# A change to a kernel

A Trainium2 kernel in raw Bass for eight cores. Each change is traced through the code before it is run; then its result is given, and at the end why.

## The inputs

From the reference program:

~~~python
D_MODEL = 1024
BATCH = 8
SEQ = 2048
DEPTH = 2
Q_BLOCK = 128
A_HEADS = 8
A_HEAD_DIM = D_MODEL // 16
A_WIDTH = A_HEADS * A_HEAD_DIM
POOL_WINDOWS = (2, 4, 8, 16)
POOL_GROUPS = len(POOL_WINDOWS)
POOL_WIDTH = D_MODEL // 4
POOL_GROUP_DIM = POOL_WIDTH // POOL_GROUPS
CONV_WIDTH = D_MODEL // 4
CONV_K = 3
N_BRANCH = 3
MIX_WIDTH = A_WIDTH + POOL_WIDTH + CONV_WIDTH
D_FF = 4 * D_MODEL
RMS_EPS = 1e-6
NEG_INF = -1e30
IN_COLS = 3 * A_WIDTH + A_HEADS + POOL_WIDTH + 3 * CONV_WIDTH + N_BRANCH * D_MODEL
def setup_inputs(seed: int = 0) -> dict:
    key = jax.random.key(seed)
    ks = jax.random.split(key, 20)
    def nrm(k, shape, std):
        return jax.random.normal(k, shape, jnp.float32) * std
    d = D_MODEL
    branch_row_scale = jnp.concatenate([
        jnp.full((A_WIDTH,), A_WIDTH ** -0.5, jnp.float32),
        jnp.full((POOL_WIDTH,), POOL_WIDTH ** -0.5, jnp.float32),
        jnp.full((CONV_WIDTH,), CONV_WIDTH ** -0.5, jnp.float32)])
    return {
        'x': nrm(ks[0], (BATCH, SEQ, d), 1.0),
        'c': nrm(ks[1], (BATCH, d), 1.0),
        'w_ada': nrm(ks[2], (DEPTH, d, 6 * d), 0.5 * d ** -0.5),
        'b_ada': nrm(ks[3], (DEPTH, 6 * d), 0.02),
        'g_mix_pre': 1.0 + nrm(ks[4], (DEPTH, d), 0.05),
        'g_mix_post': 1.0 + nrm(ks[5], (DEPTH, d), 0.05),
        'g_ff_pre': 1.0 + nrm(ks[6], (DEPTH, d), 0.05),
        'g_ff_post': 1.0 + nrm(ks[7], (DEPTH, d), 0.05),
        'w_in': nrm(ks[8], (DEPTH, d, IN_COLS), d ** -0.5),
        'b_f': 3.0 + nrm(ks[9], (DEPTH, A_HEADS), 0.1),
        'w_pool': nrm(ks[10], (DEPTH, POOL_GROUPS, POOL_GROUP_DIM, POOL_GROUP_DIM), POOL_GROUP_DIM ** -0.5),
        'pool_scale': 1.0 + nrm(ks[11], (DEPTH, POOL_WIDTH), 0.1),
        'conv_w': nrm(ks[12], (DEPTH, CONV_K, CONV_WIDTH), CONV_K ** -0.5),
        'w_branch': nrm(ks[13], (DEPTH, MIX_WIDTH, d), 1.0) * branch_row_scale[None, :, None],
        'w_out': nrm(ks[14], (DEPTH, d, d), d ** -0.5),
        'w_ff1': nrm(ks[15], (DEPTH, d, D_FF), d ** -0.5),
        'w_ff2': nrm(ks[16], (DEPTH, D_FF, d), D_FF ** -0.5),
    }
~~~

## The kernel

This version passes the check below. Parts that the changes do not touch are left out, as marked.

~~~python
import numpy as np
from contextlib import ExitStack
import concourse.bass as bass
import concourse.mybir as mybir
from concourse.bass_utils import run_bass_kernel_spmd
F32 = mybir.dt.float32
BF16 = mybir.dt.bfloat16
AF = mybir.ActivationFunctionType
ALU = mybir.AluOpType
D = 1024
S = 2048
KD = 8
TT = 512
NT = 4
DEPTH = 2
# ... lines 16 to 30 left out
class Sig:
    def __init__(self, sem):
        self.sem = sem
        self.n = 0
        self.at = {}
        self.counting = True
    def mark(self, key, by=1):
        self.n += by
        if self.counting:
            self.at[key] = self.n
        return by
    def __getitem__(self, key):
        return self.at.get(key, 1) if self.counting else self.at[key]
    def start(self):
        self.n = 0
        self.counting = False
class Idle:
    def wait_ge(self, sem, value):
        return self
    def then_inc(self, sem, by):
        return self
# ... lines 52 to 55 left out
class Banks:
    def __init__(self, full, free):
        self.full = full
# ... lines 59 to 69 left out
    def at(self, key):
        return self.bank.get(key, 0)
    def filled(self, key):
        return self.full[self.bank.get(key, 0)], self.number.get(key, 1)
# ... lines 74 to 106 left out
def fill_plan(l):
    quota, ends = [], []
    for part, gs in enumerate(((0,), (1,), (2, 3))):
        items = fill_items(l, part)
        steps = sum(1 for g, _, _ in STEPS if g in gs)
        total = sum(COST[i[0]] for i in items)
        done, at, left = 0, 0, list(items)
        for n in range(steps):
            target = total * (n + 1) // steps
            quota.append(target - done)
            done = target
            here = []
            while left and at + COST[left[0][0]] <= done:
                at += COST[left[0][0]]
                here.append(left.pop(0))
            ends.append(here)
    return quota, ends
PLAN = [fill_plan(l) for l in range(DEPTH)]
U_F1 = (32, 112)
U_F2 = (96, 176)
U_QKV = (192, 204)
U_END = 216
RES_AT = {("mix", 0): (11, 1), ("mix", 1): (19, 1), ("mix", 2): (35, .75), ("mix", 3): (46, .75),
# ... lines 130 to 135 stand in the diff
           ("f1", 0): 21, ("f1", 1): 30, ("f1", 2): 48, ("f1", 3): 60,
           ("f4", 0): 112, ("f4", 1): 115, ("f4", 2): 192, ("f4", 3): 194,
           ("p1", 0): 126, ("p1", 1): 139, ("p1", 2): 204, ("p1", 3): 214}
MULT_AT = {("f1", 0): (27, 2), ("f1", 1): (31, 2), ("f1", 2): (56, 1.25), ("f1", 3): (62, 1.25),
           ("p1", 0): (134, 1.25), ("p1", 1): (140, 1.25), ("p1", 2): (209, 2), ("p1", 3): (215, 8)}
MODU_AT = {("f1", 0): (28, 2), ("f1", 1): (32, 2), ("f1", 2): (57, 1.25), ("f1", 3): (63, 1.25),
           ("p1", 0): (135, 1.25), ("p1", 1): (141, 1.25), ("p1", 2): (210, 2), ("p1", 3): (215, 8)}
SQX_START = {("p1", 1): (192, 2), ("p1", 2): (200, 2), ("p1", 3): (207, 2)}
STAT_START = {("p1", 1): 197, ("p1", 2): 205, ("p1", 3): 212}
RSTD_START = {("p1", 1): 198, ("p1", 2): 206, ("p1", 3): 213}
MULT_START = {("p1", 1): (198, 4), ("p1", 2): (206, 4), ("p1", 3): (213, 4)}
MODU_START = {("p1", 1): (199, 3), ("p1", 2): (206, 3), ("p1", 3): (213, 4)}
def chunks_at(table, u):
    return [(what, t, k) for (what, t), (u0, rate) in table.items() for k in range(KD) if u0 + int(k / rate) == u]
def tiles_at(table, u):
# ... lines 151 to 166 stand in the diff
        out += [("v", l), ("k", l), ("q", l)]
        out += [("p2", l, c) for c in range(2)]
        out += [("p4", l, c) for c in range(KD)]
        out += [("p5", l, h) for h in range(2)]
        for hf in range(2):
            out += [("f2", l, hf, g) for g in range(8)]
            out += [("f3", l, hf, c) for c in range(KD)]
    return out
RING_ORDER = ring_order()
RING_NO = {key: n for n, key in enumerate(RING_ORDER)}
def build_nc():
    nc = bass.Bass("TRN2", target_bir_lowering=False, dynamic_dma_scratch_size=8192)
    xT_d = nc.dram_tensor("xT", [NT, 128, KD, TT], F32, kind="ExternalInput").ap()
    cT_d = nc.dram_tensor("cT", [128, KD], F32, kind="ExternalInput").ap()
    vecs_d = nc.dram_tensor("vecs", [DEPTH, 128, NV], F32, kind="ExternalInput").ap()
    cons_d = nc.dram_tensor("cons", [128, NCON_D], F32, kind="ExternalInput").ap()
    w_ada_d = nc.dram_tensor("w_ada", [DEPTH, D, 6 * D], F32, kind="ExternalInput").ap()
    w_in_d = nc.dram_tensor("w_in", [DEPTH, D, IN_COLS], F32, kind="ExternalInput").ap()
    w_pool_d = nc.dram_tensor("w_pool", [DEPTH, 4, 64, 64], F32, kind="ExternalInput").ap()
    w_br_d = nc.dram_tensor("w_branch", [DEPTH, D, D], F32, kind="ExternalInput").ap()
# ... lines 187 to 191 left out
    xff_d = nc.dram_tensor("xff", [NT, 128, KD, TT], F32, kind="Internal").ap()
    with ExitStack() as st:
        def sb(name, shape, dt):
            return st.enter_context(nc.sbuf_tensor(name, shape, dt))
        def sem(name):
            return st.enter_context(nc.semaphore(name))
        H = sb("H", [128, NT, KD, TT], BF16)
# ... lines 199 to 206 left out
        ones_bf = sb("ones_bf", [128, 128], BF16)
# ... lines 208 to 219 left out
        bias_sb = sb("bias_sb", [128, NT, 8, 16], F32)
# ... lines 221 to 224 left out
        sqy = sb("sqy", [128, 3, TT], BF16)
        sqx = sb("sqx", [128, KD, TT], BF16)
        ps = [st.enter_context(nc.psum_tensor("ps%d" % i, [128, TT], F32)) for i in range(8)]
# ... lines 228 to 247 left out
        V_sb = view(M, 32 * K1, 24 * K1, BF16).rearrange("p (a b c) -> p a b c", a=16, b=4)
        qo_m = view(M, 56 * K1, 8 * K1, BF16).rearrange("p (t c n) -> p t c n", t=2, c=4)
        qo_x = view(X, 16 * K1, 8 * K1, BF16).rearrange("p (t c n) -> p t c n", t=2, c=4)
        PT = view(X, 24 * K1, 8 * K1, BF16).rearrange("p (n t) -> p n t", n=8)
        def q_odd(t):
            return qo_m[:, t, :, :] if t < 2 else qo_x[:, t - 2, :, :]
# ... lines 254 to 259 stand in the diff
            at = (16 + 2 * kc, 2 * (kc - 16), 2 * kc)[0 if kc < 16 else 1 if kc < 24 else 2]
            return view(M, (at + tl) * K1, K1, BF16)
        def x_of(l, what, t):
            if what == "mix" and t >= 2:
                return mx2 if t == 2 else mx3
            if what == "p1" and l == 0 and t >= 2:
                return ysl[:, t - 2, :, :]
            return xsl[:, t % 2, :, :]
        def mod_slot(l, g):
            if l == 0 and g < 4:
                return view(M, g * 8 * K1, 8 * K1, BF16).rearrange("p (k n) -> p k n", k=KD)
            if MODS.index((l, g)) % 2 == 1:
                return sqx[:]
# ... lines 273 to 277 left out
        banks = Banks([sem("bank%d_full" % i) for i in range(8)], [sem("bank%d_free" % i) for i in range(8)])
# ... lines 279 to 283 left out
        vec_in = [Sig(sem("vec%d_in" % l)) for l in range(DEPTH)]
# ... lines 285 to 292 left out
        sqy_ready = Sig(sem("sqy_ready"))
        sqx_ready = Sig(sem("sqx_ready"))
# ... lines 295 to 305 left out
        bias_ready = Sig(sem("bias_ready"))
# ... lines 307 to 309 left out
        conv_ready = Sig(sem("conv_ready"))
        mean_ready = Sig(sem("mean_ready"))
        term_ready = Sig(sem("term_ready"))
        merged_ready = Sig(sem("merged_ready"))
        a_ready = Sig(sem("a_ready"))
        vones_ready = Sig(sem("vones_ready"))
# ... lines 316 to 327 stand in the diff
            return ysl[:, t % 2, :, :]
        def tables(l):
            if l < 0:
                return {}, SQX_START, STAT_START, RSTD_START, MULT_START, MODU_START
            every = RES_AT, SQX_AT, STAT_AT, RSTD_AT, MULT_AT, MODU_AT
            if l < DEPTH - 1:
                return every
            return tuple({key: at for key, at in table.items()
                          if key[0] != "p1" and key not in (("ff", 2), ("ff", 3), ("f4", 2), ("f4", 3))}
                         for table in every)
        def tensor_program(e):
            turn = [0]
            def open_bank(key, b):
                before = banks.take(key, b)
                if before > 0:
                    e.wait_ge(banks.free[b], before)
                return ps[b], banks.full[b]
# ... lines 345 to 348 left out
            def ring_slot(key):
                n = RING_NO[key]
                if n not in arrived:
                    arrived.add(n)
                    e.wait_ge(ring_in[n % RING].sem, ring_in[n % RING][n])
                return n % RING
            def modulation(l, g):
# ... lines 356 to 361 left out
                out, full = open_bank(("mod", l, g), 7)
                for jj in range(4):
                    for k in range(KD):
                        mm = e.matmul(out[:, jj:jj + 1], lhsT=w[:, k, jj * 128:(jj + 1) * 128],
                                      rhs=sc_bf[:, k:k + 1], start=k == 0, stop=k == KD - 1)
                        if (jj, k) == (3, KD - 1):
                            mm.then_inc(full, 1)
                        if k % 2 == 1:
# ... lines 370 to 390 stand in the diff
                        e.wait_ge(wf_in.sem, wf_in[l])
                    e.wait_ge(h_ready.sem, h_ready[l, "p1", t, KD - 1])
                    open_bank(("f", l, t), fbank)
                s = ring_slot(("v", l))
                out, full = pick(("v", l, t, i))
                for k in range(KD):
                    lhs = H[:, t, k, i * 128:(i + 1) * 128]
                    mv = e.matmul(out[:], lhsT=lhs, rhs=k8(s)[:, k, :], start=k == 0, stop=k == KD - 1)
                    if k == KD - 1:
                        mv.then_inc(full, 1)
                    mf = e.matmul(ps[fbank][:, i * 8:(i + 1) * 8], lhsT=lhs, rhs=wf_bf[:, k, :],
                                  start=k == 0, stop=k == KD - 1)
                    if i == 3 and k == KD - 1:
                        mf.then_inc(banks.full[fbank], 1)
                    yield
            def cum_unit(l, t, fbank):
                out, full = open_bank(("cum", l, t), fbank)
# ... lines 408 to 412 left out
                e.matmul(out[:, 32:64], lhsT=ones_f[:], rhs=sp_t[:], start=True, stop=True).then_inc(full, 1)
                yield
            def qk_unit(l, what, t, c, pick):
                s = ring_slot((what, l))
                out, full = pick((what, l, t, c))
                for k in range(KD):
                    mm = e.matmul(out[:], lhsT=k8(s)[:, k, c * 128:(c + 1) * 128], rhs=H[:, t, k, :],
                                  start=k == 0, stop=k == KD - 1)
                    if k == KD - 1:
                        mm.then_inc(full, 1)
                    yield
            def p2_unit(l, c, t, n, pick):
                s = ring_slot(("p2", l, c))
                out, full = pick(("p2", l, c, t, n))
                for k in range(KD):
                    mm = e.matmul(out[:], lhsT=k8(s)[:, k, n * 128:(n + 1) * 128], rhs=H[:, t, k, :],
                                  start=k == 0, stop=k == KD - 1)
                    if k == KD - 1:
                        mm.then_inc(full, 1)
                    yield
            def pool_unit(l, c, t):
                out, full = open_bank(("pool", l, c, t), 7)
# ... lines 435 to 438 left out
                e.matmul(out[:], lhsT=wpool_bf[:, l * 2 + c, :], rhs=pbf[t % 2], start=True, stop=True).then_inc(full, 1)
# ... lines 440 to 459 left out
            def logits(l, n):
                g, h, j = STEPS[n]
                out, full = open_bank(("s", l, n), n % 3)
# ... lines 463 to 473 left out
                mm = e.matmul(out[:, off:TT], lhsT=kT[:, j // 4, h // 2, j % 4 * 128:(j % 4 + 1) * 128],
                              rhs=q[:, h // 2, off:TT], start=True, stop=not diag)
                if diag:
                    mm = e.matmul(out[:, off:off + 128], lhsT=ident_bf[:], rhs=mneg_bf[:], start=False, stop=True)
                mm.then_inc(full, 1)
            def mix_values(l, n):
# ... lines 480 to 487 left out
                mm = e.matmul(ps[b][:, off:TT], lhsT=V_sb[:, j, h // 2, h % 2 * 64:h % 2 * 64 + 128],
# ... lines 489 to 491 left out
            def attention(l):
                quota, _ = PLAN[l]
# ... lines 494 to 504 left out
            def gates(l, c):
                s = ring_slot(("p4", l, c))
                for t in range(NT):
                    for b in range(3):
                        out, full = next_bank(("g", l, c, t, b), 8)
                        for k in range(KD):
                            mm = e.matmul(out[:], lhsT=k8(s)[:, k, b * 128:(b + 1) * 128], rhs=H[:, t, k, :],
                                          start=k == 0, stop=k == KD - 1)
                        mm.then_inc(full, 1)
                        out, full = next_bank(("b", l, c, t, b), 8)
# ... lines 515 to 523 left out
                        for k in range(k0, k1):
                            src = qT[:, t, k, :] if k < 4 else brBC[:, t, k - 4, :]
                            mm = e.matmul(out[:], lhsT=k8(s)[:, k, 384:512], rhs=src, start=k == k0, stop=k == k1 - 1)
                        mm.then_inc(full, 1)
            def out_unit(l, t, c):
                s = ring_slot(("p5", l, c // 4))
                out, full = next_bank(("y", l, t, c), 6)
                if c == 0:
                    e.wait_ge(merged_ready.sem, merged_ready[l, KD - 1, t])
                for k in range(KD):
                    mm = e.matmul(out[:], lhsT=k8(s)[:, k, c % 4 * 128:(c % 4 + 1) * 128], rhs=merged[:, t, k, :],
                                  start=k == 0, stop=k == KD - 1)
                mm.then_inc(full, 1)
            def ff1_unit(l, hf, i):
# ... lines 538 to 541 left out
                out, full = next_bank(("f1", l, hf, i), 6)
                for k in range(KD):
                    mm = e.matmul(out[:], lhsT=k8(s)[:, k, cc * 128:(cc + 1) * 128], rhs=H[:, hf * 2 + tl, k, :],
                                  start=k == 0, stop=k == KD - 1)
                mm.then_inc(full, 1)
            def ff2_unit(l, hf, i):
                c, tl = i // 2, i % 2
                s = ring_slot(("f3", l, hf, c))
                out, full = next_bank(("y2", l, hf, c, tl), 6)
                if c == 0:
                    e.wait_ge(a_ready.sem, a_ready[l, hf, 59 + 4 * tl])
                for kc in range(32):
                    mm = e.matmul(out[:], lhsT=k32(s)[:, kc, :], rhs=aT(kc, tl), start=kc == 0, stop=kc == 31)
                mm.then_inc(full, 1)
            def qkv_unit(l, t, i):
# ... lines 557 to 560 left out
                elif i < 8:
# ... lines 562 to 566 left out
            def stretch(l, units):
                _, _, stat_at, _, _, _ = tables(l)
                for u in units:
                    if u < 32:
                        out_unit(l, u // 8, u % 8)
                    elif u >= U_QKV[0]:
                        t = (u - U_QKV[0]) // 12
                        for _ in qkv_unit(l + 1, t, (u - U_QKV[0]) % 12):
                            pass
                    else:
                        hf = 0 if u < U_F1[1] else 1
                        if u < U_F2[hf]:
# ... lines 579 to 587 stand in the diff
            for g in (2, 3, 0, 1):
                for _ in modulation(0, g):
                    pass
            e.wait_ge(const_ready.sem, const_ready["ones"])
            x_stats(0, "p1", 0)
            stretch(-1, range(U_QKV[0], U_END))
            for l in range(DEPTH):
                attention(l)
                for c in range(KD):
# ... lines 597 to 633 stand in the diff
                key = ("st", nl, what, t)
                e.wait_ge(*banks.filled(key))
                if y_side:
                    if what == "mix" and t >= 2:
                        e.wait_ge(x_ready.sem, x_ready[nl, "mix", t - 2, KD - 1])
                    elif what == "f4" and t < 2:
                        e.wait_ge(x_ready.sem, x_ready[nl, "mix", t + 2, KD - 1])
                    elif what == "f4":
                        e.wait_ge(x_ready.sem, x_ready[nl, "ff", t - 2, KD - 1])
                    elif nl > 0:
                        e.wait_ge(x_ready.sem, x_ready[nl - 1, "ff", t + 2, KD - 1])
                else:
                    if t >= 2:
                        e.wait_ge(xr_ready.sem, xr_ready[nl, what, t - 2, KD - 1])
                    elif what == "f1":
                        e.wait_ge(xr_ready.sem, xr_ready[nl, "p1", t + 2, KD - 1])
                    elif nl > 0:
                        e.wait_ge(xr_ready.sem, xr_ready[nl - 1, "f1", t + 2, KD - 1])
                if (nl, what, t) == (0, "p1", 0):
                    e.wait_ge(const_ready.sem, const_ready["eps"])
                e.activation(out=dst, in_=ps[banks.at(key)][:], func=AF.Ln, bias=eps_t[:], scale=1.0 / D).then_inc(
                    banks.release(key), 1)
                e.wait_ge(*banks.released(key))
                e.activation(out=dst, in_=dst, func=AF.Exp, scale=-0.5).then_inc(
                    rstd_ready.sem, rstd_ready.mark((nl, what, t)))
            def modulate(nl, what, t, k):
                sh0, col0 = (0, 0) if what == "p1" else (24, 16)
                if k == 0:
                    if what == "f1":
                        e.wait_ge(*banks.filled(("g", nl, KD - 1, NT - 1, 2)))
                    elif nl > 0:
                        e.wait_ge(*banks.filled(("f1", nl - 1, t // 2, 63)))
                e.wait_ge(xr_ready.sem, xr_ready[nl, what, t, k])
                e.activation(out=H[:, t, k, :], in_=xr[:, k % 2, :], func=AF.Identity,
                             bias=mod_sb[:, nl, sh0 + k:sh0 + k + 1],
                             scale=der[:, nl, col0 + k:col0 + k + 1]).then_inc(
                    h_ready.sem, h_ready.mark((nl, what, t, k)))
            def evict(key, out):
                e.wait_ge(*banks.filled(key))
                e.activation(out=out, in_=ps[banks.at(key)][:], func=AF.Copy).then_inc(banks.release(key), 1)
            def evict_v(l, t, i):
                key = ("v", l, t, i)
                e.wait_ge(*banks.filled(key))
# ... lines 677 to 686 left out
            def qkv_unit(l, t, i):
                if on_act(t, i):
# ... lines 689 to 692 left out
                    else:
                        key = ("q", l, t, i - 8)
                        e.wait_ge(*banks.filled(key))
                        e.activation(out=qT[0:64, t, i - 8, :], in_=ps[banks.at(key)][0:64, :], func=AF.Copy).then_inc(
# ... lines 697 to 701 left out
            def probabilities(l, n):
                g, h, j = STEPS[n]
                off = max(0, j * 128 - g * TT)
                if n == 0:
                    if l == 0:
                        e.wait_ge(xr_ready.sem, xr_ready[0, "p1", 1, KD - 1])
# ... lines 708 to 712 left out
                e.activation(out=PT[:, n % 8, off:TT], in_=ps[n % 3][:, off:TT], func=AF.Exp,
                             bias=bias_sb[:, g, h, j:j + 1], scale=0.125).then_inc(banks.release(("s", l, n)), 1)
            def take_sums(l, g, h):
# ... lines 716 to 723 left out
                e.wait_ge(*banks.filled(key))
                e.activation(out=xr[pr, slot, :], in_=ps[banks.at(key)][lr, :], func=AF.Copy).then_inc(
                    sums_ready.sem, sums_ready.mark((l, g, h)))
                if g == 0:
                    e.activation(out=rx[pr, slot, :], in_=ps[banks.at(key)][pr, :], func=AF.Copy).then_inc(
                        banks.release(key), 1)
            def conv_pool(l, c, t, n):
# ... lines 731 to 733 left out
                if s == 0 and n == 0:
                    if l == 0:
                        e.wait_ge(xr_ready.sem, xr_ready[0, "p1", 3, KD - 1])
                    else:
                        e.wait_ge(x_ready.sem, x_ready[l - 1, "ff", 3, KD - 1])
                        e.wait_ge(x_out[2].sem, x_out[2][l - 1, "ff"])
                        e.wait_ge(xr_ready.sem, xr_ready[l, "p1", 3, KD - 1])
                if s >= 2:
                    p, q = divmod(s - 2, 4)
                    e.wait_ge(conv_ready.sem, conv_ready[l, p, q, "conv"])
                    if n == 3:
                        e.wait_ge(mean_ready.sem, mean_ready[l, p, q])
                        e.wait_ge(win_ready.sem, win_ready[l, (s - 1) // 4, (s - 1) % 4])
                dst = {0: chs[:, s % 2, :], 2: cbs[:, s % 2, :], 3: pus[:, s % 2, 16:528]}[n]
                evict(("p2", l, c, t, n), dst)
            def pooled(l, c, t):
                key = ("pool", l, c, t)
                e.wait_ge(*banks.filled(key))
                e.activation(out=brBC[:, t, c, :], in_=ps[banks.at(key)][:], func=AF.Identity,
                             scale=vec_sb[:, l, V_PSCALE + c:V_PSCALE + c + 1]).then_inc(banks.release(key), 1)
            def attention(l):
                _, ends = PLAN[l]
# ... lines 756 to 767 left out
            def gates(l, c):
                for t in range(NT):
                    for b in range(3):
# ... lines 771 to 777 left out
                        e.wait_ge(*banks.filled(key))
                        e.activation(out=gsl[:, i % 4, :], in_=ps[banks.at(key)][:], func=AF.Sigmoid).then_inc(
                            banks.release(key), 1)
            def out_unit(l, t, c):
                if c % 2 == 1:
                    if (t, c) == (0, 1):
                        e.wait_ge(merged_ready.sem, merged_ready[l, KD - 1, NT - 1])
                    if t >= 2:
                        e.wait_ge(x_ready.sem, x_ready[l, "mix", t - 2, c])
                    evict(("y", l, t, c), y_of("mix", t)[:, c, :])
# ... lines 788 to 797 stand in the diff
                e.activation(out=relus[i % 2], in_=ps[banks.at(key)][:], func=AF.Relu).then_inc(
                    banks.release(key), 1)
            def ff2_unit(l, hf, i):
                c, tl = i // 2, i % 2
                if i == 0:
                    e.wait_ge(a_ready.sem, a_ready[l, hf, 63])
                    before = ("mix", 3) if hf == 0 else ("ff", 1)
                    e.wait_ge(x_ready.sem, x_ready[(l,) + before + (KD - 1,)])
                evict(("y2", l, hf, c, tl), y_of("f4", hf * 2 + tl)[:, c, :])
                square_y(l, "f4", hf * 2 + tl, c)
            def stretch(l, units):
                _, sqx_at, _, rstd_at, _, modu_at = tables(l)
                for u in units:
                    if u < 32:
                        out_unit(l, u // 8, u % 8)
                    elif u >= U_QKV[0]:
                        qkv_unit(l + 1, (u - U_QKV[0]) // 12, (u - U_QKV[0]) % 12)
                    else:
                        hf = 0 if u < U_F1[1] else 1
                        if u < U_F2[hf]:
                            ff1_unit(l, hf, u - U_F1[hf])
                        else:
                            ff2_unit(l, hf, u - U_F2[hf])
                    for what, t in tiles_at(rstd_at, u):
                        reciprocal_root(layer_of(what, l), what, t)
                    for what, t, k in chunks_at(sqx_at, u):
                        square_x(layer_of(what, l), what, t, k)
                    for what, t, k in chunks_at(modu_at, u):
                        modulate(layer_of(what, l), what, t, k)
# ... lines 827 to 834 left out
            for l in range(DEPTH):
# ... lines 836 to 838 left out
                last = l == DEPTH - 1
# ... lines 840 to 842 left out
        def vector_program(e):
            def modulation(l, g):
# ... lines 845 to 848 left out
                e.wait_ge(*banks.filled(key))
                e.tensor_tensor(out=ml[:, g * 4:(g + 1) * 4], in0=ps[7][:, 0:4],
                                in1=vl[:, V_BADA + g * 4:V_BADA + (g + 1) * 4], op=ALU.add).then_inc(
# ... lines 852 to 854 left out
                if g == 3:
                    e.scalar_tensor_tensor(out=dl[:, 0:8], in0=ml[:, 8:16], scalar=1.0, in1=vl[:, V_GMPRE:V_GMPRE + 8],
                                           op0=ALU.add, op1=ALU.mult).then_inc(mod_ready.sem, mod_ready.mark((l, g)))
# ... lines 858 to 860 left out
                if g == 9:
                    e.scalar_tensor_tensor(out=dl[:, 16:24], in0=ml[:, 32:40], scalar=1.0, in1=vl[:, V_GFPRE:V_GFPRE + 8],
                                           op0=ALU.add, op1=ALU.mult).then_inc(mod_ready.sem, mod_ready.mark((l, g)))
# ... lines 864 to 867 left out
            def multiply(nl, what, t, k):
                src = x_of(nl, "mix" if what == "f1" else "p1", t)
                if k == 0:
                    e.wait_ge(rstd_ready.sem, rstd_ready[nl, what, t])
# ... lines 872 to 883 left out
                    e.wait_ge(rstd_ready.sem, rstd_ready[l, "mix" if what == "mix" else "f4", t])
# ... lines 885 to 909 left out
                        e.wait_ge(h_ready.sem, h_ready[0, "p1", 1, KD - 1])
                    else:
                        e.wait_ge(x_out[3].sem, x_out[3][l - 1, "ff"])
                        e.wait_ge(h_ready.sem, h_ready[l, "p1", 3, KD - 1])
# ... lines 914 to 1044 left out
            def attention(l):
                _, ends = PLAN[l]
# ... lines 1047 to 1079 left out
            def gates(l, c):
                for t in range(NT):
                    acc = accs[:, t % 2, :]
# ... lines 1083 to 1104 left out
                        e.wait_ge(x_ready.sem, x_ready[l, "mix", t - 2, c])
# ... lines 1106 to 1112 left out
                    e.wait_ge(x_out[t].sem, x_out[t][l, "mix"])
# ... lines 1114 to 1116 left out
            def stretch(l, units):
                res_at, _, _, _, mult_at, _ = tables(l)
                for u in units:
                    if u < 32:
                        out_unit(l, u // 8, u % 8)
                    elif u >= U_QKV[0]:
                        qkv_unit(l + 1, (u - U_QKV[0]) // 12, (u - U_QKV[0]) % 12)
                    else:
                        hf = 0 if u < U_F1[1] else 1
                        if u < U_F2[hf]:
                            ff1_unit(l, hf, u - U_F1[hf])
                    for what, t, k in chunks_at(res_at, u):
                        residual(l, what, t, k)
                    for what, t, k in chunks_at(mult_at, u):
                        multiply(layer_of(what, l), what, t, k)
# ... lines 1132 to 1139 left out
            for l in range(DEPTH):
# ... lines 1141 to 1143 left out
                last = l == DEPTH - 1
# ... lines 1145 to 1148 left out
        def gpsimd_program(e):
            loaded = [0]
# ... lines 1151 to 1180 left out
            def next_weights():
                n = loaded[0]
                loaded[0] += 1
                key, s = RING_ORDER[n], n % RING
                if n >= RING:
                    e.wait_ge(*banks.filled(last_group(RING_ORDER[n - RING])))
                if key[0] == "v":
                    l = key[1]
                    if l > 0:
                        e.wait_ge(*banks.filled(("f", l - 1, 3)))
                    e.dma_start(out=wf_bf[:], in_=w_in_d[l].rearrange("(k p) n -> p k n", p=128)[:, :, C_F:C_F + 8]
                                ).then_inc(wf_in.sem, wf_in.mark(l, 16))
                for dst, src in pieces(key, s):
                    e.dma_start(out=dst, in_=src).then_inc(ring_in[s].sem, ring_in[s].mark(n, 16))
            def ada(l, g):
                return w_ada_d[l].rearrange("(k p) n -> p k n", p=128)[:, :, g * 512:(g + 1) * 512]
            def mod_weights(i):
                l, g = MODS[i]
                if i >= 2:
                    e.wait_ge(*banks.filled(("mod",) + MODS[i - 2]))
                e.dma_start(out=mod_slot(l, g), in_=ada(l, g)).then_inc(
                    mod_in[i % 2].sem, mod_in[i % 2].mark(i, 16))
            def windows(l, c, t):
# ... lines 1204 to 1209 left out
                if t == 0:
                    e.memset(pu[:, 0:16], 0.0).then_inc(win_ready.sem, win_ready.mark((l, c, t, "halo")))
                else:
                    e.tensor_copy(out=pu[:, 0:16], in_=pus[:, 1 - s % 2, 512:528]).then_inc(
                        win_ready.sem, win_ready.mark((l, c, t, "halo")))
                e.wait_ge(win_ready.sem, win_ready[l, c, t, "halo"])
                e.tensor_tensor(out=w1s[:, 1:528], in0=pu[:, 1:528], in1=pu[:, 0:527], op=ALU.add).then_inc(
                    win_ready.sem, win_ready.mark((l, c, t, 2)))
                e.wait_ge(win_ready.sem, win_ready[l, c, t, 2])
                if c == 0:
                    e.tensor_tensor(out=w2s[hi, 3:528], in0=w1s[hi, 3:528], in1=w1s[hi, 1:526], op=ALU.add).then_inc(
                        win_ready.sem, win_ready.mark((l, c, t)))
                    return
                e.tensor_tensor(out=w2s[:, 3:528], in0=w1s[:, 3:528], in1=w1s[:, 1:526], op=ALU.add).then_inc(
                    win_ready.sem, win_ready.mark((l, c, t, 4)))
                e.wait_ge(win_ready.sem, win_ready[l, c, t, 4])
                e.tensor_tensor(out=w1s[:, 7:528], in0=w2s[:, 7:528], in1=w2s[:, 3:524], op=ALU.add).then_inc(
                    win_ready.sem, win_ready.mark((l, c, t, 8)))
# ... lines 1228 to 1233 stand in the diff
                e.memset(V_sb[:, :, :, 64:128], 1.0).then_inc(vones_ready.sem, vones_ready.mark(l))
# ... lines 1235 to 1247 stand in the diff
                else:
                    e.wait_ge(xr_ready.sem, xr_ready[0, "p1", 1, KD - 1])
                e.wait_ge(qzero_ready.sem, qzero_ready[l, 1])
                e.memset(qo_x[0:64, :, :, :].rearrange("p t c n -> p (t c n)"), 0.0).then_inc(
                    qzero_ready.sem, qzero_ready.mark(l))
            def attention(l):
                _, ends = PLAN[l]
                for n in range(len(STEPS)):
                    for item in ends[n]:
                        what = item[0]
                        if what in ("v", "k", "q") and item[1:] == (3, 3):
                            next_weights()
                        elif what == "p2" and item[3] == 3:
                            if item[2] == 3:
                                next_weights()
                            windows(l, item[1], item[2])
                        elif what == "mod" and item[1] + 2 < len(MODS):
# ... lines 1265 to 1268 left out
            for _ in range(3):
                next_weights()
            e.memset(wpool_bf[:], 0.0).then_inc(wzero_ready.sem, wzero_ready.mark(0))
            value_ones(0)
            e.dma_start(out=ident_bf[:], in_=cons_d[:, CON_ID:CON_ID + 128]).then_inc(
                ident_in.sem, ident_in.mark(0, 16))
            e.dma_start(out=mneg_bf[:], in_=cons_d[:, CON_MNEG:CON_MNEG + 128]).then_inc(
                mneg_in.sem, mneg_in.mark(0, 16))
            e.wait_ge(wzero_ready.sem, wzero_ready[0])
            for l in range(DEPTH):
                for g in range(4):
# ... lines 1280 to 1297 stand in the diff
            def store(t, dst, src, key):
                e.dma_start(out=dst, in_=src).then_inc(x_out[t].sem, x_out[t].mark(key, 16))
            e.dma_start(out=c_sb[:], in_=cT_d).then_inc(c_in.sem, c_in.mark(0, 16))
            e.dma_start(out=vec_sb[:, 0, :], in_=vecs_d[0]).then_inc(vec_in[0].sem, vec_in[0].mark(0, 16))
            def first_x(t):
                for half in range(2):
                    k0 = half * 4
                    e.dma_start(out=x_of(0, "p1", t)[:, k0:k0 + 4, :], in_=xT_d[t, :, k0:k0 + 4, :]).then_inc(
# ... lines 1306 to 1313 left out
            for l in range(DEPTH):
                src = xT_d if l == 0 else xff_d
                last = l == DEPTH - 1
                if l == 0:
                    e.wait_ge(*banks.filled(("mod",) + MODS[-1]))
                else:
                    for t in range(NT):
                        e.wait_ge(x_out[t].sem, x_out[t][l - 1, "ff"])
                    e.wait_ge(xr_ready.sem, xr_ready[l, "p1", 3, KD - 1])
                e.wait_ge(mean_ready.sem, mean_ready[l, 1, 3])
                e.wait_ge(*banks.filled(("pool", l, 1, 3)))
                load(0, xsl[:, 0, :, :], src[0], (l, "mix"))
                e.wait_ge(*banks.filled(("o", l, 3, 7)))
                load(1, xsl[:, 1, :, :], src[1], (l, "mix"))
                load(3, mx3, src[3], (l, "mix"))
                e.wait_ge(*banks.filled(("b", l, KD - 1, NT - 1, 0)))
                load(2, mx2, src[2], (l, "mix"))
                for t in (2, 3):
                    e.wait_ge(x_ready.sem, x_ready[l, "mix", t, KD - 1])
                    store(t, xmix_d[l, t - 2], x_of(l, "mix", t), (l, "mix"))
                for t in range(NT):
# ... lines 1335 to 1339 left out
                    if t < 2:
                        e.wait_ge(x_out[t].sem, x_out[t][l, "ff"])
                        e.wait_ge(x_out[t + 2].sem, x_out[t + 2][l, "mix"])
                        if not last:
                            e.wait_ge(xr_ready.sem, xr_ready[l + 1, "p1", t, KD - 1])
                        load(t + 2, xsl[:, t, :, :], xmix_d[l, t], (l, "ff"))
            for t in range(NT):
                e.wait_ge(x_out[t].sem, x_out[t][DEPTH - 1, "ff"])
# ... lines 1348 to 1411 left out
~~~

## The check

Each version is built for the chip and then run in the instruction-level simulator with its race detector on. The run must end, and the outputs must be finite and agree with the reference within bounds. A version can fail by a data race, a semaphore race, a deadlock, NaN or inf, wrong values, a read of memory that it has not written, or a refusal by the build. The simulator fills memory that was never written with NaN and refuses most reads of bytes that still belong to an earlier tile. The race detector takes semaphore waits and drains, with what follows from them, as order. Queue order serves between TensorE's matmuls and transposes, except in the row-tile case below; on another engine it does not order a compute instruction's write after an earlier compute instruction's read, whatever the distance. It also counts as data races, when nothing orders them, two engines on one PSUM bank and 32-partition quadrant, reads included; two matmuls from different row tiles of one tiling mode into one bank and quadrant; and two Pool instructions in which different Q7 cores both read or both write the same 16 partitions, the cores being counted from each operand's start partition. A wait on an engine's compute instruction covers its earlier compute instructions. Most reads of SBUF or PSUM bytes last written under another tensor's name are refused, padding included.

## Change 1, to the kernel above

~~~diff
--- before.py
+++ after.py
@@ -130,6 +130,8 @@
           ("ff", 0): (113, .75), ("ff", 1): (124, .75), ("ff", 2): (193, 1), ("ff", 3): (201, 1)}
 SQX_AT = {("f1", 0): (12, 1), ("f1", 1): (21, 1), ("f1", 2): (36, .75), ("f1", 3): (48, .75),
           ("p1", 0): (114, .75), ("p1", 1): (127, .75), ("p1", 2): (194, 1), ("p1", 3): (205, 1)}
+STAT_Y_AT = {("mix", 0): 9, ("mix", 1): 17, ("mix", 2): 25, ("mix", 3): 33,
+             ("f4", 0): 111, ("f4", 1): 113, ("f4", 2): 191, ("f4", 3): 192}
 STAT_AT = {("f1", 0): 20, ("f1", 1): 29, ("f1", 2): 47, ("f1", 3): 59,
            ("p1", 0): 125, ("p1", 1): 138, ("p1", 2): 203, ("p1", 3): 213}
 RSTD_AT = {("mix", 0): 10, ("mix", 1): 18, ("mix", 2): 26, ("mix", 3): 34,
@@ -151,16 +153,13 @@
     return [key for key, at in table.items() if at == u]
 def layer_of(what, l):
     return l + 1 if what == "p1" else l
-def y_chunk_before(u):
-    if 2 <= u < 34:
-        return "mix", (u - 2) // 8, (u - 2) % 8
-    for hf in range(2):
-        v = u - 1 - U_F2[hf]
-        if 0 <= v < 15:
-            return "f4", hf * 2 + v % 2, v // 2
-        if u == (U_F1[1] + 1, U_QKV[0])[hf]:
-            return "f4", hf * 2 + 1, 7
-    return None
+def ends_weights(u):
+    if u < 32:
+        return u in (27, 31)
+    if u >= U_QKV[0]:
+        return False
+    hf = 0 if u < U_F1[1] else 1
+    return (u - U_F1[hf]) % 8 == 7 if u < U_F2[hf] else (u - U_F2[hf]) % 2 == 1
 def ring_order():
     out = []
     for l in range(DEPTH):
@@ -254,6 +253,12 @@
         merged = view(M, 16 * K1, 32 * K1, BF16).rearrange("p (t k n) -> p t k n", t=NT, k=KD)
         mx2 = view(M, 0, 16 * K1, F32).rearrange("p (k t) -> p k t", k=KD)
         mx3 = view(M, 48 * K1, 16 * K1, F32).rearrange("p (k t) -> p k t", k=KD)
+        sqy_of = (sqy[:, 0, :], sqy[:, 1, :])
+        sqx_of = (sqx[:, 0, :], sqx[:, 1, :])
+        accx = sqx[:, 2:4, :].rearrange("p n t -> p (n t)").bitcast(F32)
+        sumx = sqx[:, 4, :]
+        accy = (sqx[:, 5:7, :].rearrange("p n t -> p (n t)").bitcast(F32), bias_sb[:].rearrange("p g h j -> p (g h j)"))
+        sumy = (sqx[:, 7, :], sqy[:, 2, :])
         relus = (bias_sb[:].rearrange("p g h j -> p (g h j)"),
                  sqy[:, 0:2, :].rearrange("p n t -> p (n t)").bitcast(F32))
         def aT(kc, tl):
@@ -316,12 +321,13 @@
         qzero_ready = Sig(sem("qzero_ready"))
         wzero_ready = Sig(sem("wzero_ready"))
         win_ready = Sig(sem("win_ready"))
-        sqy_read = Sig(sem("sqy_read"))
+        accy_ready = Sig(sem("accy_ready"))
+        accx_ready = Sig(sem("accx_ready"))
         sigs = x_in + [s for pair in x_start for s in pair] + x_out + vec_in + wpool_in + ring_in + first_mod_in + mod_in + [
             cons_in, c_in, ident_in, mneg_in, wf_in, sc_ready, sqy_ready, sqx_ready, rstd_ready, h_ready,
             softplus_ready, sums_ready, att_ready, relu_ready, const_ready, mod_ready, xr_ready, yr_ready, x_ready, bias_ready,
             div_ready, conv_ready, mean_ready, term_ready, merged_ready, a_ready, vones_ready, qzero_ready, qhalf_ready, half_ready, wzero_ready,
-            win_ready, sqy_read]
+            win_ready, accy_ready, accx_ready]
         def on_act(t, i):
             return t < 2 and i % 2 == 1
         def y_of(what, t):
@@ -370,21 +376,12 @@
                             yield
             def x_stats(nl, what, t):
                 out, full = open_bank(("st", nl, what, t), 6 if what == "p1" else 7)
-                for k in range(KD):
-                    e.wait_ge(sqx_ready.sem, sqx_ready[nl, what, t, k])
-                    mm = e.matmul(out[:], lhsT=ones_bf[:], rhs=sqx[:, k, :], start=k == 0, stop=k == KD - 1)
-                mm.then_inc(full, 1)
-            def y_stats(l, what, t, k):
-                b = 6 + (t % 2 if what == "f4" else 0)
-                if k == 0:
-                    open_bank(("st", l, what, t), b)
-                e.wait_ge(sqy_ready.sem, sqy_ready[l, what, t, k])
-                n = sqy_ready.at.get((l, what, t, k), 1) - 1
-                mm = e.matmul(ps[b][:], lhsT=ones_bf[:], rhs=sqy[:, n % 3, :], start=k == 0, stop=k == KD - 1)
-                if k < KD - 1:
-                    mm.then_inc(sqy_read.sem, sqy_read.mark((l, what, t, k)))
-                else:
-                    mm.then_inc(banks.full[b], 1)
+                e.wait_ge(accx_ready.sem, accx_ready[nl, what, t, KD - 1])
+                e.matmul(out[:], lhsT=ones_bf[:], rhs=sumx, start=True, stop=True).then_inc(full, 1)
+            def y_stats(l, what, t):
+                out, full = open_bank(("st", l, what, t), 6 + (t % 2 if what == "f4" else 0))
+                e.wait_ge(accy_ready.sem, accy_ready[l, what, t, KD - 1])
+                e.matmul(out[:], lhsT=ones_bf[:], rhs=sumy[t % 2], start=True, stop=True).then_inc(full, 1)
             def v_unit(l, t, i, pick, fbank):
                 if i == 0:
                     if t == 0:
@@ -579,9 +576,9 @@
                             ff1_unit(l, hf, u - U_F1[hf])
                         else:
                             ff2_unit(l, hf, u - U_F2[hf])
-                    before = y_chunk_before(u)
-                    if before and l >= 0:
-                        y_stats(l, *before)
+                    for what, t in tiles_at(STAT_Y_AT, u):
+                        if l >= 0:
+                            y_stats(l, what, t)
                     for what, t in tiles_at(stat_at, u):
                         x_stats(layer_of(what, l), what, t)
             e.wait_ge(sc_ready.sem, sc_ready[0])
@@ -597,37 +594,44 @@
                     gates(l, c)
                 last = l == DEPTH - 1
                 stretch(l, range(0, U_QKV[0] if last else U_END))
-            y_stats(DEPTH - 1, "f4", 3, 7)
+            y_stats(DEPTH - 1, "f4", 3)
         def scalar_program(e):
-            last_x_stats = [None]
-            squared_y = []
+            last_x_tile = [None]
+            last_y_tile = [None, None]
+            squared_x = [None, None]
+            squared_y = [None, None]
+            turn_y = [1]
             def square_x(nl, what, t, k):
                 src = x_of(nl, "mix" if what == "f1" else "p1", t)
-                if k == 0:
-                    if last_x_stats[0]:
-                        e.wait_ge(*banks.filled(last_x_stats[0]))
-                    last_x_stats[0] = ("st", nl, what, t)
+                if k == 0 and last_x_tile[0]:
+                    e.wait_ge(accx_ready.sem, accx_ready[last_x_tile[0] + (KD - 1,)])
+                if k > 0:
+                    if squared_x[k % 2]:
+                        e.wait_ge(accx_ready.sem, accx_ready[squared_x[k % 2]])
+                    squared_x[k % 2] = (nl, what, t, k)
+                last_x_tile[0] = (nl, what, t)
                 if what == "f1":
                     e.wait_ge(x_ready.sem, x_ready[nl, "mix", t, k])
                 elif nl > 0:
                     e.wait_ge(x_ready.sem, x_ready[nl - 1, "ff", t, k])
                 elif k % 4 == 0:
                     e.wait_ge(x_start[t][k // 4].sem, x_start[t][k // 4][0])
-                e.activation(out=sqx[:, k, :], in_=src[:, k, :], func=AF.Square).then_inc(
+                e.activation(out=sqx_of[k % 2] if k else accx, in_=src[:, k, :], func=AF.Square).then_inc(
                     sqx_ready.sem, sqx_ready.mark((nl, what, t, k)))
             def square_y(l, what, t, k):
-                n = sqy_ready.n
-                if n >= 3:
-                    old = squared_y[n - 3]
-                    if old[3] < KD - 1:
-                        e.wait_ge(sqy_read.sem, sqy_read[old])
-                    else:
-                        e.wait_ge(*banks.filled(("st",) + old[:3]))
-                squared_y.append((l, what, t, k))
+                if k == 0:
+                    if last_y_tile[t % 2]:
+                        e.wait_ge(accy_ready.sem, accy_ready[last_y_tile[t % 2] + (KD - 1,)])
+                    last_y_tile[t % 2] = (l, what, t)
+                else:
+                    n = turn_y[0] = 1 - turn_y[0]
+                    if squared_y[n]:
+                        e.wait_ge(accy_ready.sem, accy_ready[squared_y[n]])
+                    squared_y[n] = (l, what, t, k)
                 key = ("y", l, t, k) if what == "mix" else ("y2", l, t // 2, k, t % 2)
                 e.wait_ge(*banks.released(key))
-                e.activation(out=sqy[:, n % 3, :], in_=y_of(what, t)[:, k, :], func=AF.Square).then_inc(
-                    sqy_ready.sem, sqy_ready.mark((l, what, t, k)))
+                e.activation(out=sqy_of[turn_y[0]] if k else accy[t % 2], in_=y_of(what, t)[:, k, :],
+                             func=AF.Square).then_inc(sqy_ready.sem, sqy_ready.mark((l, what, t, k)))
             def reciprocal_root(nl, what, t):
                 y_side = what in ("mix", "f4")
                 dst = (ry if y_side else rx)[:, t % 2, :]
@@ -788,10 +792,8 @@
                 square_y(l, "mix", t, c)
             def ff1_unit(l, hf, i):
                 key = ("f1", l, hf, i)
-                if i == 0:
-                    e.wait_ge(bias_ready.sem, bias_ready[l, 3])
-                elif i == 1:
-                    e.wait_ge(*banks.filled(("st", l) + (("mix", 3) if hf == 0 else ("f4", 1))))
+                if i < 2:
+                    e.wait_ge(accy_ready.sem, accy_ready[(l,) + (("mix", 3) if hf == 0 else ("f4", 1)) + (KD - 1,)])
                 else:
                     e.wait_ge(a_ready.sem, a_ready[l, hf, i - 2])
                 e.wait_ge(*banks.filled(key))
@@ -1228,6 +1230,52 @@
                 e.wait_ge(win_ready.sem, win_ready[l, c, t, 8])
                 e.tensor_tensor(out=w2s[hi, 15:528], in0=w1s[hi, 15:528], in1=w1s[hi, 7:520], op=ALU.add).then_inc(
                     win_ready.sem, win_ready.mark((l, c, t)))
+            turn_y = [1]
+            last_sum = [None, None, None]
+            def add_y(l, what, t, k):
+                if k == 0:
+                    return
+                turn_y[0] = 1 - turn_y[0]
+                acc = accy[t % 2]
+                if k == KD - 1:
+                    if last_sum[t % 2]:
+                        e.wait_ge(*banks.filled(last_sum[t % 2]))
+                    last_sum[t % 2] = ("st", l, what, t)
+                if k > 1:
+                    e.wait_ge(accy_ready.sem, accy_ready[l, what, t, k - 1])
+                e.wait_ge(sqy_ready.sem, sqy_ready[l, what, t, k])
+                e.tensor_tensor(out=sumy[t % 2] if k == KD - 1 else acc, in0=acc, in1=sqy_of[turn_y[0]],
+                                op=ALU.add).then_inc(accy_ready.sem, accy_ready.mark((l, what, t, k)))
+            def add_x(nl, what, t, k):
+                if k == 0:
+                    return
+                if k == KD - 1:
+                    if last_sum[2]:
+                        e.wait_ge(*banks.filled(last_sum[2]))
+                    last_sum[2] = ("st", nl, what, t)
+                if k > 1:
+                    e.wait_ge(accx_ready.sem, accx_ready[nl, what, t, k - 1])
+                e.wait_ge(sqx_ready.sem, sqx_ready[nl, what, t, k])
+                e.tensor_tensor(out=sumx if k == KD - 1 else accx, in0=accx, in1=sqx_of[k % 2],
+                                op=ALU.add).then_inc(accx_ready.sem, accx_ready.mark((nl, what, t, k)))
+            def stretch(l, units):
+                _, sqx_at, _, _, _, _ = tables(l)
+                for u in units:
+                    if u == U_QKV[0]:
+                        e.wait_ge(qzero_ready.sem, qzero_ready[l + 1, 1])
+                    if ends_weights(u) and loaded[0] < len(RING_ORDER):
+                        next_weights()
+                    if u < 32:
+                        add_y(l, "mix", u // 8, u % 8)
+                    elif u < U_QKV[0]:
+                        hf = 0 if u < U_F1[1] else 1
+                        if u >= U_F2[hf]:
+                            add_y(l, "f4", hf * 2 + (u - U_F2[hf]) % 2, (u - U_F2[hf]) // 2)
+                    for what, t, k in chunks_at(sqx_at, u):
+                        add_x(layer_of(what, l), what, t, k)
+                    if u == U_QKV[0] - 1 and l < DEPTH - 1:
+                        value_ones(l + 1)
+                        query_zeros(l + 1)
             def value_ones(l):
                 if l > 0:
                     e.wait_ge(*banks.filled(("y2", l - 1, 1, KD - 1, 1)))
@@ -1235,13 +1283,20 @@
             def query_zeros(l):
                 if l > 0:
                     e.wait_ge(*banks.filled(("y2", l - 1, 1, KD - 1, 1)))
+                    e.wait_ge(accx_ready.sem, accx_ready[l, "p1", 1, KD - 1])
                 else:
                     e.wait_ge(*banks.filled(("mod", 0, 1)))
+                if l > 0:
+                    e.wait_ge(accy_ready.sem, accy_ready[l - 1, "f4", 3, KD - 1])
+                if l == 0:
+                    e.wait_ge(accx_ready.sem, accx_ready[0, "p1", 0, KD - 1])
                 e.wait_ge(vones_ready.sem, vones_ready[l])
                 e.memset(qT[64:128, :, :, :].rearrange("p t c n -> p (t c n)"), 0.0).then_inc(
                     qzero_ready.sem, qzero_ready.mark((l, 0)))
                 e.memset(qo_m[0:64, :, :, :].rearrange("p t c n -> p (t c n)"), 0.0).then_inc(
                     qzero_ready.sem, qzero_ready.mark((l, 1)))
+            def late_query_zeros(l):
+                e.wait_ge(accx_ready.sem, accx_ready[l, "p1", 3, KD - 1])
                 if l > 0:
                     e.wait_ge(x_out[3].sem, x_out[3][l - 1, "ff"])
                     e.wait_ge(xr_ready.sem, xr_ready[l, "p1", 3, KD - 1])
@@ -1280,18 +1335,22 @@
                     r0 = (g % 2) * 64
                     e.dma_start(out=wpool_bf[r0:r0 + 64, l * 2 + g // 2, r0:r0 + 64], in_=w_pool_d[l, g]).then_inc(
                         wpool_in[l * 4 + g].sem, wpool_in[l * 4 + g].mark(0, 16))
+            for k in range(KD):
+                add_x(0, "p1", 0, k)
             query_zeros(0)
+            stretch(-1, range(U_QKV[0], U_END))
+            late_query_zeros(0)
             e.wait_ge(*banks.filled(("st", 0, "p1", 3)))
             for i in range(2):
                 mod_weights(i)
             for l in range(DEPTH):
                 attention(l)
-                end = RING_NO[("q", l + 1)] + 1 if l < DEPTH - 1 else len(RING_ORDER)
-                while loaded[0] < end:
+                for _ in range(KD):
                     next_weights()
-                if l < DEPTH - 1:
-                    value_ones(l + 1)
-                    query_zeros(l + 1)
+                last = l == DEPTH - 1
+                stretch(l, range(0, U_QKV[0] if last else U_END))
+                if not last:
+                    late_query_zeros(l + 1)
         def sync_program(e):
             def load(t, dst, src, key):
                 e.dma_start(out=dst, in_=src).then_inc(x_in[t].sem, x_in[t].mark(key, 16))
~~~

### Trace

1. Hunks in order.
 - `STAT_Y_AT` is added, and `ends_weights` replaces `y_chunk_before`.
 - New views: sqx rows 0-1 are `sqx_of`, 2-3 `accx`, 4 `sumx`, 5-6 `accy[0]`, 7 `sumy[0]`. `bias_sb` becomes `accy[1]`; sqy rows 0-1 are `sqy_of` and row 2 is `sumy[1]`.
 - `sqy_read` is replaced by `accy_ready` and `accx_ready`.
 - The statistics become one ones-matmul per tile, in banks 6/7.
 - `square_x` and `square_y` write accumulators and two-slot squares.
 - ACT `ff1_unit` waits on Pool instead of on `bias_ready` and the stat bank.
 - Pool gains `add_y`, `add_x` and `stretch`; `query_zeros` is split.
 - Pool's main loop issues weight loads unit by unit.

2. Shapes and legality. `accx` is 2 x 512 bf16, which is 512 fp32 per partition starting at byte 2048, so it is aligned. `bias_sb` flattens to 4*8*16 = 512 fp32. The adds are SBUF only, so Pool's lack of a PSUM port does not matter. They mix fp32 and bf16 inputs, and the last one writes bf16, which suits `ones_bf` as the other matmul operand. Rounding each partition's sum once to bf16 is about 2^-9 relative and averages over 128 partitions.

3. Do ACT and Pool agree on sqy slots? Both `turn_y` start at 1 and flip on k > 0. In mix, unit u = 1 gives slot 0, u = 2 slot 1, u = 8 (k = 0) no flip. In ff2, i = 0 and i = 1 are k = 0 for tiles 0 and 1, then i = 2 flips. Pool uses `(u - U_F2[hf]) % 2` and `// 2`, the same order as ACT's `i % 2`, `i // 2`. After 7 flips per tile both sides still match.

4. Hazards on the square slots. ACT's `squared_y[n]` waits for the add that read the slot two squares earlier. `squared_x[k % 2]` does the same: k = 3 waits for add k = 1, and k = 1 of the next tile for k = 7. For k = 1 Pool reads the accumulator that ACT wrote at k = 0, and the wait for `sqx_ready[...,1]` covers ACT's earlier write. Later adds wait for `k - 1`. Rewriting an accumulator at k = 0 waits for the previous tile's k = 7, and `sumx`/`sumy` rewrites wait for the matmul through `banks.filled(last_sum...)`.

5. Is `bias_sb` safe as `accy[1]`? The first ACT write is `square_y(l,"mix",1,0)`, with no wait of its own. The exponentials that read `bias_sb` release score banks; later PE matmuls in those banks, then `banks.released(key)` on a y bank, bring the order back to ACT. The dropped `bias_ready[l, 3]` wait must be covered by the exponentials' own wait, whose lines 708-712 are left out. In the other direction, layer 1's bias follows a `cum` matmul; a cumulative sum needs the forget logits of four `v` steps, so it comes after u = 192, where PE runs `y_stats` for ("f4",3) and waits for the last add. That orders the reuse.

6. relus. Relu 0 writes `bias_sb` and relu 1 writes sqy rows 0-1. Both now wait for the k = 7 add of ("mix",3) or ("f4",1), the last readers of both regions. Going back, ff2 i = 0 waits for `a_ready[l, hf, 63]`. Row 2 is outside relu's view.

7. Does sqx collide with the modulation slots? Odd MODS load all of sqx. The loads follow `banks.filled(("st", 0, "p1", 3))`, after the last `sumx` read and therefore after the last add. Sync waits for the last modulation before loading x, and ACT's first write to rows 5-6 at u = 0 follows a y matmul that PE issued after every modulation matmul. This closes.

8. Ring counts. Three loads come first, then five in attention (v, k, q and two p2), making 8. Eight more give 16: p4 3-7, p5 0-1 and f2 g0, indices 8-15. Stretch adds 2 (u = 27, 31), then 8+8 per half: 2 + 32 = 34, total 50. A layer has 47 entries, so 50 is exactly layer 1's v, k, q, the old `end`. Layer 1 goes 50+5+8 = 63, plus 31, stopping at 94 through the `loaded[0] <` guard. With the ring of three implied by the initial loads, u = 27 frees p5 0 and u = 39 frees f2 g0, matching the unit that has just ended. PE unit 40 needs index 16, issued at Pool u = 27, so loads stay ahead.

9. Can the new chain deadlock? The statistics sit at u = 9, 17, 25, 33, 111, 113, 191, 192; their last adds are at 7, 15, 23, 31, 110, 111, 190, 191. `next_weights` at u waits only for PE unit u. ACT at 32 waits for Pool at 31; ACT at 112 for Pool at 111. x squares end at 19, 28, 45, 57, 123, 136, 201, 212 with stats at 20, 29, 47, 59, 125, 138, 203, 213. The start stretch ends squares at 195, 203, 210 with stats at 197, 205, 212. Every dependence points to the same or an earlier unit.

10. Start-up. ACT's square k = 3 waits for Pool's add k = 1, which sits before `query_zeros(0)` and needs only squares, queued DMA issues and Pool's own earlier memset of `wpool_bf`. Pool then waits for ("mod",0,1), which PE finishes before `x_stats(0, "p1", 0)`. Is bank 7 a trap at u = 192, now opened there rather than near 178? The old code already held bank 7 across `qkv_unit` at 192, so a unit taking it would have hung then; opening later only shortens the hold.

11. Pool cores. `qT[64:128]` counts cores from partition 64, so it conflicts with full-partition adds. `query_zeros` waits for the last `accx_ready`, `accy_ready` and `vones_ready` first, and `stretch` waits for `qzero_ready[l + 1, 1]` at u = 192 before any later full add. The last `w2s[hi]` window reaches `add_y` through pooling, branch matmuls, y and `sqy_ready`. The Trainium skill's GPSIMD page says consecutive Pool instructions are no barrier between cores; these waits answer that. `qo_x[0:64]` starts at 0, so it has the same cores as the full operands.

12. Late zeros. `late_query_zeros(0)` now waits for the ("p1",3) add, so `qzero_ready[0]` comes later. Would a start-stretch q eviction need it? For layer 1 that mark already waited for the final `xr_ready`, scheduled at u = 215, while tiles 0 and 1 are evicted before; with code shared across layers those tiles cannot need it. The eviction lines are left out.

13. Weighing. No fault was met. The riskiest access is Pool and ACT using `bias_sb` as `accy[1]`; the PE wait `accy_ready[l, what, t, KD - 1]` at u = 192 closes its reuse, and `ff1_unit`'s wait closes the relu side. What remains is left-out lines about bias and q eviction. The forecast is a pass.

Verdict before the run: it passes the check (chance of passing: 83 in 100).

### Result

The version passed the check. It also gave the right result on a Trainium2 chip.

## Why change 1 passed

A near version failed with a data race:

~~~text
RaceCondition: Serialization hazard (Pool instruction with Q7 core 4 writing SBUF partitions 64-79 then Pool instruction with Q7 core 0 writing SBUF partitions 64-79): the earlier instruction is Pool instruction #31 and engine Pool is only synchronized with Pool instructions through #30 when the current instruction issues; two Q7 cores both reading, or both writing, the same 16 SBUF partitions at the same time can corrupt data and hang the Pool engine (seen on trn2 hardware). Make the Pool engine wait for the earlier instruction's completion before it issues the current one.
Earlier instruction:
[cut]
~~~

From that version to this one:

~~~diff
--- before.py
+++ after.py
@@ -1262,4 +1262,6 @@
                 _, sqx_at, _, _, _, _ = tables(l)
                 for u in units:
+                    if u == U_QKV[0]:
+                        e.wait_ge(qzero_ready.sem, qzero_ready[l + 1, 1])
                     if ends_weights(u) and loaded[0] < len(RING_ORDER):
                         next_weights()
@@ -1282,6 +1284,11 @@
                 if l > 0:
                     e.wait_ge(*banks.filled(("y2", l - 1, 1, KD - 1, 1)))
+                    e.wait_ge(accx_ready.sem, accx_ready[l, "p1", 1, KD - 1])
                 else:
                     e.wait_ge(*banks.filled(("mod", 0, 1)))
+                if l > 0:
+                    e.wait_ge(accy_ready.sem, accy_ready[l - 1, "f4", 3, KD - 1])
+                if l == 0:
+                    e.wait_ge(accx_ready.sem, accx_ready[0, "p1", 0, KD - 1])
                 e.wait_ge(vones_ready.sem, vones_ready[l])
                 e.memset(qT[64:128, :, :, :].rearrange("p t c n -> p (t c n)"), 0.0).then_inc(
@@ -1290,4 +1297,5 @@
                     qzero_ready.sem, qzero_ready.mark((l, 1)))
             def late_query_zeros(l):
+                e.wait_ge(accx_ready.sem, accx_ready[l, "p1", 3, KD - 1])
                 if l > 0:
                     e.wait_ge(x_out[3].sem, x_out[3][l - 1, "ff"])
~~~

The tightest spot is `query_zeros`. The change gives Pool full-height adds starting at partition 0, next to `e.memset(qT[64:128, ...` starting at partition 64. Cores are counted from the operand's start (settled rule), so partitions 64-79 are core 4's in an add and core 0's in the memset.

The near version has neither the `accx_ready` and `accy_ready` waits in `query_zeros` nor the `qzero_ready[l + 1, 1]` wait in `stretch`. Its message names core 4, then core 0, both writing partitions 64-79, with #31 unwaited and Pool synchronized only through #30. The pair is not printed. Likely #31 is the k = 7 add of `add_x(0, "p1", 0, k)`: each add waits for `k - 1`, so k = 6 would be #30, and `vones_ready` covers only an older memset. This version closes it with `e.wait_ge(accx_ready.sem, accx_ready[0, "p1", 0, KD - 1])`. For layer 1, the `("p1", 1)` and `("f4", 3)` waits cover the last adds, at 136 and 191.

The `qzero_ready` wait guards the other direction, memset before later adds. The Trainium skill's GPSIMD page states that consecutive Pool instructions are no barrier between cores. The old kernel had no such adds there, and `vones_ready` ordered its full-height memset.

The trace in hindsight. The forecast was right. Step 11 decided it: it found the core mismatch between `qT[64:128]` and the full-partition adds and named the waits that close it, in both directions. No step that the verdict rests on is false; only step 9's "waits only for PE unit u" is too strong, since the load of layer 1's `v` also waits for `banks.filled(("f", l - 1, 3))`, which layer 0's attention has already filled. Recounts agree: 47 ring entries per layer, 8, 16 and 50 loads, then 63 plus 31 making 94, and x squares ending at 19, 28, 45, 57, 123, 136, 201 and 212. Step 13 ranked `bias_sb` as the riskiest access, while the near version broke at step 11's place. Steps 5 and 12 leaned on left-out bias and eviction lines, step 8 on a ring of three inferred from the initial loads, and step 11 on the left-out path from `w2s[hi]` to `add_y`. The pass settles these for the checker; the chip run showed a right result.

To carry over. When new full-height work moves onto Pool beside an instruction whose operand starts at partition 64, check that a completion wait stands between the last such instruction and the next one, in both directions and for every layer's branch.
